# A change to a kernel

A Trainium2 kernel in raw Bass. Each change is traced through the code before it is run; then its result is given, and at the end why.

## The inputs

From the reference program:

~~~python
D_MODEL = 2048
BATCH = 1
SEQ = 512
DEPTH = 1
DEC_BATCH = 8
DEC_SEQ = 8
PAST_LEN = 1024
PAGE_SIZE = 128
HEAD_DIM = 128
POOL_WINDOWS = (2, 4, 8, 16)
POOL_GROUPS = len(POOL_WINDOWS)
POOL_GROUP_WIDTH = D_MODEL // 16
POOL_WIDTH = POOL_GROUPS * POOL_GROUP_WIDTH
POOL_STATE = max(POOL_WINDOWS) - 1
FOX_HEADS = D_MODEL // 256
FOX_WIDTH = FOX_HEADS * HEAD_DIM
MEM_HEADS = 4
MEM_WIDTH = MEM_HEADS * HEAD_DIM
N_MEM = 256
N_BRANCH = 3
IN_COLS = POOL_WIDTH + 3 * FOX_WIDTH + FOX_HEADS + MEM_WIDTH + N_BRANCH * D_MODEL
Q_BLOCK = 128
FORGET_BIAS = 3.0
PEER_HEADS = 8
PEER_N_KEYS = 128
PEER_N_EXPERTS = PEER_N_KEYS * PEER_N_KEYS
PEER_KEY_DIM = 256
PEER_HALF = PEER_KEY_DIM // 2
PEER_TOPK = 16
PEER_BLOCK = 128
RMS_EPS = 1e-6
kernel_name = "pool_fox_mem_peer_hybrid_step"
F32 = jnp.float32
~~~

The reference program's inputs, by name, type and shape:

~~~text
x_prompt: float32 [1, 512, 2048]
x_sample: float32 [8, 8, 2048]
cache_k: float32 [1, 80, 128, 8, 128]
cache_v: float32 [1, 80, 128, 8, 128]
cache_logf: float32 [1, 80, 128, 8]
state_pool: float32 [1, 8, 15, 512]
cache_mem_k: float32 [1, 8, 256, 4, 128]
cache_mem_v: float32 [1, 8, 256, 4, 128]
page_table: int32 [8, 8]
mem_prompt: float32 [1, 256, 2048]
norm_mix_g: float32 [1, 2048]
w_in: float32 [1, 2048, 10248]
b_f: float32 [1, 8]
pool_w: float32 [1, 4, 128, 128]
pool_scale: float32 [1, 512]
mem_norm_g: float32 [1, 2048]
w_mem_k: float32 [1, 2048, 512]
w_mem_v: float32 [1, 2048, 512]
w_up_pool: float32 [1, 512, 2048]
w_up_fox: float32 [1, 1024, 2048]
w_up_mem: float32 [1, 512, 2048]
w_out: float32 [1, 2048, 2048]
norm_ffn_g: float32 [1, 2048]
w_peer_q: float32 [1, 2048, 2048]
peer_subkeys: float32 [1, 8, 2, 128, 128]
peer_u: float32 [1, 16384, 2048]
peer_v: float32 [1, 16384, 2048]
norm_final_g: float32 [2048]
~~~

## The kernel

This version passes the check below. Parts that the changes do not touch are left out, as marked.

~~~python
import numpy as np
from contextlib import ExitStack
import concourse.bass as bass
from concourse import mybir
F32, F32R, I32, U32 = mybir.dt.float32, mybir.dt.float32r, mybir.dt.int32, mybir.dt.uint32
ACT, ALU, AX = mybir.ActivationFunctionType, mybir.AluOpType, mybir.AxisListType
D = 2048
P = 128
KC = D // P
T_P, T_S = 512, 64
T = T_P + T_S
DB, DT = 8, 8
# ... lines 13 to 21 left out
PH, PK, PTOP, NKEY = 8, 16, 16, 128
NEXP = PH * PTOP
N_EXPERTS = NKEY * NKEY
NTILE = N_EXPERTS // P
GRP = 8
TB, TPB = T - P, T_P - P
ND = TB - P
NB = 4
COLS, ROWS = [ND, 0, P, 2 * P], [P, P, P, ND - 2 * P]
# ... lines 31 to 37 left out
O_IDENT, O_SMALL, O_MKT, O_MVTOK, O_GB, O_ATT, O_Z, O_R1 = 0, 512, 1536, 5632, 9728, 17920, 27168, 103200
O_X1 = O_ATT
# ... lines 40 to 42 left out
def build(nc, a):
    ctx = ExitStack()
    def at(name, shape, dtype, offset):
        return nc.alloc_sbuf_tensor_at(name, shape, dtype, offset=BASE + offset)
    live = []
    def sem(name):
        live.append(nc.alloc_semaphore(name=name))
        return live[-1]
# ... lines 51 to 54 left out
    with ctx:
        gates_dram = nc.dram_tensor("gates_scratch", [NGATE, P, TB], F32, kind="Internal").ap()
        acts_dram = nc.dram_tensor("activations_scratch", [NTILE, P, ND], F32, kind="Internal").ap()
        x1_dram = nc.dram_tensor("x1_scratch", [TB, D], F32, kind="Internal").ap()
        mem_dram = nc.dram_tensor("mem_scratch", [P, 2048], F32, kind="Internal").ap()
        route_dram = nc.dram_tensor("routes_scratch", [N_EXPERTS * ND, 1], F32, kind="Internal").ap()
# ... lines 61 to 70 left out
        g_row = at("g_row", [P, D], F32, O_GB)
        raw = at("w_raw", [P, 4, 1024], F32, O_W)
# ... lines 73 to 76 left out
        def stream_sems(tag):
            return dict(loaded=[sem(f"{tag}_w_loaded{k}") for k in range(4)], hi=sem(f"{tag}_hi_ready"), lo=sem(f"{tag}_lo_ready"),
                        mm=sem(f"{tag}_half_done"), act=sem(f"{tag}_act_drained"))
        def load_half(sp, q, j, rows):
            if j >= 4:
                sp.wait_ge(q["mm"], j - 3)
            sp.dma_start(raw[:, j % 4, :], rows).then_inc(q["loaded"][j % 4], 16)
        def hi_half(act, q, j):
            act.wait_ge(q["loaded"][j % 4], 16 * (j // 4 + 1))
            nc.scalar.activation(w_hi[:, j % 4, :], raw[:, j % 4, :], ACT.Copy).then_inc(q["hi"], 1)
        def lo_half(dve, q, j):
            dve.wait_ge(q["hi"], j + 1)
            nc.vector.tensor_tensor(w_lo[:, j % 4, :], raw[:, j % 4, :], w_hi[:, j % 4, :].bitcast(F32), ALU.subtract).then_inc(q["lo"], 1)
        def multiply_half(pe, q, par, h, x_hi, x_lo, cn, out, before=None):
# ... lines 91 to 101 left out
        def mem_norm_programs(load, x_of, x_hi, x_lo, stat, xn, ahead):
# ... lines 103 to 128 left out
            def on_dve(dve):
# ... lines 130 to 140 left out
                for b in range(2):
                    for g in range(4):
                        dve.wait_ge(s_hi, 4 * b + g + 1)
                        nc.vector.tensor_tensor(x_lo[:, 4 * g:4 * g + 4, b * P:(b + 1) * P], turned(b, g),
                                                x_hi[:, 4 * g:4 * g + 4, b * P:(b + 1) * P].bitcast(F32), ALU.subtract).then_inc(s_lo, 1)
# ... lines 146 to 172 left out
        s_ahi, s_alo, s_used = sem("first_w_hi"), sem("first_w_lo"), sem("first_w_used")
# ... lines 174 to 180 left out
        def a_hi(act, j):
            act.wait_ge(s_al[j % 8], 16 * (j // 8 + 1))
            if j >= 6:
                act.wait_ge(s_used, j - 5)
            nc.scalar.activation(wa_hi[:, j % 6, :], w_a[:, j % 8, :], ACT.Copy).then_inc(s_ahi, 1)
        def a_lo(dve, j):
            dve.wait_ge(s_ahi, j + 1)
            nc.vector.tensor_tensor(wa_lo[:, j % 8, :], w_a[:, j % 8, :], wa_hi[:, j % 6, :].bitcast(F32), ALU.subtract).then_inc(s_alo, 1)
# ... lines 189 to 202 left out
        with nc.Block() as block:
# ... lines 204 to 258 left out
            def _(dve):
# ... lines 260 to 270 left out
                def lo_out():
                    for g in range(4):
                        dve.wait_ge(s_xh, g + 1)
                        nc.vector.tensor_tensor(xf_lo[:, 4 * g:4 * g + 4, :], tps[:, g, :].rearrange("p (c t) -> p c t", c=4),
                                                xf_hi[:, 4 * g:4 * g + 4, :].bitcast(F32), ALU.subtract).then_inc(s_xlo, 1)
# ... lines 276 to 297 left out
            def _(pe):
# ... lines 299 to 313 left out
                for n in range(NM):
                    for h in range(2):
                        pe.wait_ge(q["lo"], 2 * n + h + 1)
# ... lines 317 to 328 left out
        recycle(keep=[*s_al, s_ahi, s_alo, s_used, s_vt, s_vo, s_mout])
# ... lines 330 to 339 left out
        h_first = at("h_first", [P, D], F32, O_GB)
        neg_first = at("negsel_first", [FOX, FOX, P], F32, O_GB)
# ... lines 342 to 425 left out
        with nc.Block() as block:
            @block.sync
            def _(sp):
                for j in range(4, 2 * NA):
                    if j >= 8:
                        sp.wait_ge(s_used, j - 7)
                    sp.dma_start(w_a[:, j % 8, :], a_half(j)).then_inc(s_al[j % 8], 16)
                for k in (2, 3, 0, 1):
                    sp.wait_ge(s_used, max(j for j in range(2 * NA) if j % 8 == k) + 1)
                    sp.dma_start(raw[:, k, :], half_rows("w_z", 2 * U0 + k)).then_inc(q1["loaded"][k], 16)
# ... lines 436 to 459 left out
            def _(act):
                def drain(g):
                    act.wait_ge(s_used, min(4 * g + 4, 2 * UP_A))
# ... lines 463 to 555 left out
                for n in range(KC):
                    act.wait_ge(s_used, 2 * (Q_A + n) + 2)
# ... lines 558 to 562 left out
            def _(dve):
# ... lines 564 to 571 left out
                def windows(g, w):
                    src, sh, lo = fa, 1, 1
                    while sh < w:
                        dst = fb if src is not fb else fc
                        link(nc.vector.tensor_tensor(dst[:, lo + sh - 1:PW0], src[:, lo + sh - 1:PW0], src[:, lo - 1:PW0 - sh], ALU.add))
                        src, lo, sh = dst, lo + sh, 2 * sh
                    source[g] = src, sh
                def less_self(g):
# ... lines 580 to 584 left out
                    nc.vector.tensor_tensor(pooled[:, 0:16], t16[:], u[:, 0:16], ALU.subtract)
                    nc.vector.scalar_tensor_tensor(out=pooled[:, 16:P], in0=src[:, 32:PW0], scalar=1.0 / w, in1=u[:, 16:P],
                                                   op0=ALU.mult, op1=ALU.subtract).then_inc(s_pd, 1)
# ... lines 588 to 596 left out
                def summed():
                    dve.wait_ge(s_fa, 3)
                    dve.wait_ge(s_fv, 2)
                    nc.vector.tensor_tensor(logf[:, 0:P], lf1[:], lf2[:], ALU.subtract).then_inc(s_fv, 1)
# ... lines 601 to 654 left out
                for n in range(KC):
                    par = (n + 1) % 2
                    dve.wait_ge(s_used, 2 * (UP_A + n) + 2)
# ... lines 658 to 666 left out
                for n in range(KC):
                    dve.wait_ge(s_used, 2 * (OUT_A + n) + 2)
# ... lines 669 to 689 left out
            def _(pe):
                def one(i, x, out, before=None, rows=False):
                    for h in range(2):
# ... lines 693 to 703 left out
                        last.then_inc(s_used, 1)
                def half_pair(t):
# ... lines 706 to 718 left out
                    last.then_inc(s_used, n)
# ... lines 720 to 834 left out
        for name in ("hi", "lo", "mm", "act"):
# ... lines 836 to 875 left out
        JOBS_Z, JOBS_M, JOBS_O = 158, 20, 36
        n2_p = at("negsel_p", [40, FOX, P], F32, O_GB)
        negsel_p = at("negsel_p_r", [40, FOX, P], F32R, O_GB)
        negsel_s = at("negsel_s", [DB * FOX, DB, FOX * DT], F32, O_GB + 4096)
        smask = at("smask", [FOX * DT, DB, T_S], F32, O_GB + 6144)
# ... lines 881 to 899 left out
        def take_v_row(dve, r, s_row_, s_used_, n, slot):
# ... lines 901 to 904 left out
            nc.vector.scalar_tensor_tensor(out=x1_first[:], in0=slot, scalar=dots_first[:, e:e + 1], in1=x1_first[:],
# ... lines 906 to 913 left out
        with nc.Block() as block:
# ... lines 915 to 920 left out
            def _(pool):
# ... lines 922 to 932 left out
                for k in range(8):
                    pool.dma_start(cells[k], zero[:].unsqueeze(1).to_broadcast([P, N_EXPERTS * ND // (8 * P * 512), 512])).then_inc(s_z1, 16)
# ... lines 935 to 1030 left out
            def _(dve):
# ... lines 1032 to 1044 left out
                def windows(g, w):
                    src, sh, lo = source[g]
                    while sh < w:
# ... lines 1048 to 1050 left out
                        nc.vector.tensor_tensor(dst[:, lo + sh - 1:PW], src[:, lo + sh - 1:PW], src[:, lo - 1:PW - sh], ALU.add)
                        link(nc.vector.tensor_tensor(d3[:, :, lo + sh:SW], s3[:, :, lo + sh:SW], s3[:, :, lo:SW - sh], ALU.add))
                        src, lo, sh = dst, lo + sh, 2 * sh
                    source[g] = (src, sh, lo)
                def less_self(g):
# ... lines 1056 to 1059 left out
                    nc.vector.scalar_tensor_tensor(out=pooled[:, 0:TPB], in0=src[:, 16:PW], scalar=1.0 / w, in1=u[:, 0:TPB],
                                                   op0=ALU.mult, op1=ALU.subtract)
                    nc.vector.scalar_tensor_tensor(out=pooled[:, TPB:TB].rearrange("p (b t) -> p b t", b=DB),
                                                   in0=src[:, PW:].rearrange("p (b c) -> p b c", b=DB)[:, :, 16:SW],
                                                   scalar=1.0 / w, in1=u[:, TPB:TB].rearrange("p (b t) -> p b t", b=DB),
                                                   op0=ALU.mult, op1=ALU.subtract).then_inc(s_pd, 1)
# ... lines 1066 to 1077 left out
                def sigmoid_log():
                    dve.wait_ge(s_fa, 3)
                    dve.wait_ge(s_fv, 2)
                    nc.vector.tensor_tensor(logf[:, P:T], lt1[:], lt2[:], ALU.subtract).then_inc(s_fv, 1)
# ... lines 1082 to 1096 left out
                def shift():
                    nc.vector.tensor_tensor(ebest_f[:], best_f[:], best_f[:, :, 0:1].to_broadcast([P, PH, PTOP]), ALU.subtract).then_inc(s_eb, 1)
                def unpack():
# ... lines 1100 to 1109 left out
                    nc.vector.tensor_tensor(steps_f[:, :, 1:PTOP], tidx_ff[:, :, 0, 1:PTOP], tidx_ff[:, :, 0, 0:PTOP - 1], ALU.subtract)
# ... lines 1111 to 1144 left out
                def x_low(k):
                    c0, c1 = X_PARTS[k]
                    dve.wait_ge(s_xsh, k + 1)
                    nc.vector.tensor_tensor(x_lo[:, c0:c1, :], x_t[:, c0:c1, :], x_hi[:, c0:c1, :].bitcast(F32), ALU.subtract).then_inc(s_xsl, 1)
# ... lines 1149 to 1169 left out
            def _(pe):
# ... lines 1171 to 1174 left out
                def one(i, s):
                    for h in range(2):
                        pe.wait_ge(q1["lo"], 4 * i + 2 * s + h + 1)
# ... lines 1178 to 1209 left out
        with nc.Block() as block:
# ... lines 1211 to 1229 left out
            def _(dve):
# ... lines 1231 to 1237 left out
                nc.vector.scalar_tensor_tensor(out=c2_p[32:40, :], in0=c_p[:], scalar=1.0 / SCALE, in1=c2_p[0:FOX, :].bitcast(F32),
                                               op0=ALU.mult, op1=ALU.subtract)
# ... lines 1240 to 1308 left out
        S = {c: {x: sem(f"att_{w}_{x}") for x in ("logits", "max", "negmax", "exps", "recips", "probs", "weighted", "drained")}
             for c, w in (("p", "prompt"), ("s", "sample"))}
# ... lines 1311 to 1328 left out
        with nc.Block() as block:
# ... lines 1330 to 1362 left out
            def _(dve):
                def negmax(c, n):
# ... lines 1365 to 1376 left out
                    else:
                        dve.sem_inc(q["max"], 1)
                    m = 3 if len(parts) > 1 else 0
                    nc.vector.tensor_scalar(nmax[c][:, n % 2:n % 2 + 1], stat[c][:, n % 2, m:m + 1], -SCALE, None, ALU.mult).then_inc(q["negmax"], 1)
                def normalise(c, n):
# ... lines 1382 to 1388 left out
                    else:
                        dve.sem_inc(q["recips"], 1)
# ... lines 1391 to 1473 left out
            def _(pe):
# ... lines 1475 to 1489 left out
                def keys_item(item):
# ... lines 1491 to 1501 left out
                    if item == k_items[u][-1]:
                        pe.wait_ge(s_ku, j + 1)
                        pe.sem_inc(S["s"]["logits"], 1)
# ... lines 1505 to 1508 left out
                def keys_pair(u, k):
# ... lines 1510 to 1513 left out
                    if k < 0:
                        for b in range(2):
                            for g in range(2):
                                r0, half = b * 64 + 32 * g, slice(32 * g, 32 * g + 32)
                                dst = s_logits[2][r0:r0 + 32, 0:T_S]
                                nc.tensor.matmul(dst, ident[0:64, half], smask[:, 2 * u + b, :], start=True, stop=False, tile_position=(0, r0))
                                nc.tensor.matmul(dst, negsel_s[:, 2 * u + b, half],
# ... lines 1521 to 1566 left out
                def values_item(item):
# ... lines 1568 to 1577 left out
                    if u >= PAIRS:
# ... lines 1579 to 1583 left out
                        if done:
                            pe.wait_ge(s_vu, j + 1)
                            pe.sem_inc(S["s"]["weighted"], 1)
# ... lines 1587 to 1632 left out
        g_in = at("g_in", [P, 2, 3, TB], F32, O_GB)
        tmp = at("merge_tmp", [P, 2, TB], F32, O_GB + 24 * TB)
# ... lines 1635 to 1646 left out
        O_T = O_X1 + NB * D * 4
        x1 = at("x1", [P, NB, D], F32, O_X1)
# ... lines 1649 to 1664 left out
        with nc.Block() as block:
            @block.sync
            def _(sp):
                for j in range(2 * KC):
                    load_half(sp, q3, j, half_rows("w_up", j))
                for j in range(4):
                    sp.wait_ge(q3["mm"], 2 * KC - 3 + j)
                    sp.dma_start(raw[:, j, :], half_rows("w_out", j)).then_inc(q4["loaded"][j], 16)
# ... lines 1673 to 1675 left out
            def _(pool):
# ... lines 1677 to 1686 left out
                for b in range(NB):
                    pool.dma_start(x1[0:ROWS[b], b, :], a["x"][P + COLS[b]:P + COLS[b] + ROWS[b], :]).then_inc(s_xl, 16)
# ... lines 1689 to 1694 left out
            def _(act):
# ... lines 1696 to 1701 left out
                def squares(n):
# ... lines 1703 to 1711 left out
                    for b in range(NB):
                        last = nc.scalar.activation(junk[0:ROWS[b], n % 2, b, :], x1[0:ROWS[b], b, n * P:(n + 1) * P], ACT.Square,
# ... lines 1714 to 1739 left out
            def _(dve):
                def branches(g):
                    dve.wait_ge(s_bh, g + 1)
                    nc.vector.tensor_tensor(bt_lo[:, 4 * g:4 * g + 4, :], b_t[:, 4 * g:4 * g + 4, :],
                                            bt_hi[:, 4 * g:4 * g + 4, :].bitcast(F32), ALU.subtract).then_inc(s_bl, 1)
# ... lines 1745 to 1757 left out
                def merge_lo(n):
                    dve.wait_ge(s_mh, n + 1)
                    nc.vector.tensor_tensor(m_lo[:, n, :], merged[:], m_hi[:, n, :].bitcast(F32), ALU.subtract).then_inc(s_ml, 1)
                def added(n):
# ... lines 1762 to 1764 left out
                    dst = x1[:, 0:3, n * P:(n + 1) * P]
                    nc.vector.tensor_tensor(dst, tps[:, n % 4, 0:3 * P].rearrange("p (b t) -> p b t", b=3), dst, ALU.add)
                    dst = x1[0:ROWS[3], 3, n * P:(n + 1) * P]
# ... lines 1768 to 1798 left out
            def _(pe):
                for n in range(KC):
# ... lines 1801 to 1804 left out
                    for h in range(2):
                        pe.wait_ge(q3["lo"], 2 * n + h + 1)
# ... lines 1807 to 1810 left out
                def turn_out(n):
# ... lines 1812 to 1814 left out
                    for b in range(NB):
                        last = nc.tensor.transpose(tps[0:ROWS[b], n % 4, b * P:(b + 1) * P], mo[:, n % 2, COLS[b]:COLS[b] + ROWS[b]], ident[:])
                    last.then_inc(s_ot, 1)
                for n in range(KC):
                    for h in range(2):
                        pe.wait_ge(q4["lo"], 2 * n + h + 1)
# ... lines 1821 to 1839 left out
        wide_hi = [at("w_hi_a", [P, 2, 1024], F32R, O_W + 16384), at("w_hi_b", [P, 2, 1024], F32R, O_X1 + D * 4)]
        wide_lo = [at("w_lo_a", [P, 2, 1024], F32R, O_W + 24576), at("w_lo_b", [P, 2, 1024], F32R, O_X1 + 2 * D * 4)]
        q6 = stream_sems("peer")
        def slot(j):
            k = j % 4
            return wide_hi[k // 2][:, k % 2, :], wide_lo[k // 2][:, k % 2, :]
        def split_hi(act, i, s, q):
            for h in range(2):
                j = 2 * s + h
                act.wait_ge(q["loaded"][j % 4], 16 * (i + j // 4 + 1))
                act.wait_ge(q["mm"], 4 * i + j + 1)
                nc.scalar.activation(slot(j)[0], raw[:, j % 4, :], ACT.Copy).then_inc(q["hi"], 1)
        def split_lo(dve, i, s, q):
            for h in range(2):
                j = 2 * s + h
                dve.wait_ge(q["hi"], 4 * i + j + 1)
                hi, lo = slot(j)
                nc.vector.tensor_tensor(lo, raw[:, j % 4, :], hi.bitcast(F32), ALU.subtract).then_inc(q["lo"], 1)
        def multiply_table(par, h, cn, q, before=None):
            for c in range(8):
                cc = 8 * h + c
                if before:
                    before(cc)
                wh, wl = (w[:, c * P:(c + 1) * P] for w in slot(2 * par + h))
# ... lines 1864 to 1871 stand in the diff
                sp.dma_start(raw[:, j, :], half_rows(name, j)).then_inc(q["loaded"][j], 16)
        NQ = 2 * PH
        NCAND = 80
        NS_ = NQ + NTILE
        NGAT, NSCT = NEXP, 5 * NEXP // 2
        HSCT = NSCT // PH
        QCOLS = [TB - P + P // 2, 0, P, 2 * P]
        JOBS_U = NEXP * 2 - JOBS_Z - JOBS_M - JOBS_O
        eidx = at("eidx", [P, NB, NEXP], I32, O_MKT)
        route = at("route", [P, NB, NEXP], I32, O_MKT + NB * NEXP * 4)
        gate = at("gate", [P, NB, NEXP], F32, O_MKT + 2 * NB * NEXP * 4)
        wts = at("weights", [P, NGAT], F32, O_MKT + 3 * NB * NEXP * 4)
        iota = at("iota16", [P, PTOP], F32, O_MKT + 3 * NB * NEXP * 4 + 512)
        tok = at("token", [P, 8], F32, O_MKT + 3 * NB * NEXP * 4 + 576)
        SUMS = 4
        gsum = at("gate_sums", [P, SUMS, 3, PTOP], F32, O_MKT + 3 * NB * NEXP * 4 + 640)
        hrow = tps[:].rearrange("p a c -> p (a c)")
        place = [O_X1]
# ... lines 1890 to 1898 left out
        assert place[0] <= O_X1 + D * 4
        place = [O_X1 + 3 * D * 4]
# ... lines 1901 to 1915 left out
        same = then("same_expert", [P, 3, PTOP, 3 * PTOP], F32)
        sk = then("sk", [P, 2, 2, NKEY], F32)
        a_out = then("a_out", [P, 2, ND], F32)
        dots = then("dots", [P, NGAT], F32)
        assert place[0] <= O_ZT
        rows_at = [O_R1T, O_R2T, O_GB, O_T, O_ZT]
        NROW = len(rows_at)
        ring = [at(f"ring{k}", [P, D], F32, o) for k, o in enumerate(rows_at)]
        q7 = stream_sems("peerv")
        s_con = sem("peer_constants")
        s_nm, s_nrt, s_nr, s_nd = (sem(f"ffn_norm_{x}") for x in ("mean", "root", "rstd", "diagonal"))
        s_nt, s_nhi, s_nlo = (sem(f"ffn_norm_{x}") for x in ("chunk_turned", "chunk_hi", "chunk_lo"))
        s_skl = [sem(f"subkeys_loaded{k}") for k in range(2)]
        s_sco, s_cop, s_lst, s_tk = (sem(f"topk_{x}") for x in ("scores", "scores_copied", "lists_done", "chain"))
        s_eb, s_ex, s_head = (sem(f"topk_{x}") for x in ("best_shifted", "exps", "head_done"))
        s_hr, s_wts, s_geld = sem("h_row_ready"), sem("first_weights_ready"), sem("gates_applied")
# ... lines 1932 to 1942 stand in the diff
        U_IN = GROUP - 2
        def stripe(s):
            g, r = divmod(s, GROUP)
            if g < PH:
                return ("q", 2 * g + r) if r < 2 else ("u", U_IN * g + r - 2)
            return "u", s - NQ
        HEAD_STEPS = {4: ("list0",), 5: ("list1",), 6: ("list2",), 7: ("list3",), 8: ("candidates", "choose0"),
                      9: ("choose1",), 10: ("choose2", "choose3"), 11: ("shift",), 12: ("unpack",), 13: ("look_up0",), 14: ("look_up1",),
                      15: ("number", "weigh"), 16: ("sums0", "sums1"), 17: ("sums2",)}
# ... lines 1952 to 1959 stand in the diff
                for name in names:
                    plan.setdefault(GROUP * h + r, []).append((h, name))
        exp_at = {s + 1: h for s in plan for h, name in plan[s] if name == "shift"}
# ... lines 1963 to 1980 stand in the diff
            for kind, by in (("u", u_rows_by), ("v", v_rows_by)):
                n0 = sum(k == kind for k, _ in order)
                order += [(kind, n) for n in range(n0, by(s))]
            taken_by[s] = len(order)
        order += [("u", n) for n in range(u_rows_by(NS_ - 1), NGAT)] + [("v", n) for n in range(v_rows_by(NS_ - 1), JOBS_U)]
        NROWS = len(order)
        LAST_U = max(n for n, (kind, _) in enumerate(order) if kind == "u")
        def taken_in(q):
            s = sum(q >= taken_by[s] for s in range(NS_))
            if s == NS_:
                return 2 * NS_
            q0 = taken_by[s - 1] if s else 0
            return 2 * s + (q - q0 >= (taken_by[s] - q0) // 2)
        AHEAD = 6
# ... lines 1995 to 2001 stand in the diff
            def half(j, k):
                kind, n = stripe(j // 2)
                row = (2 * n + j % 2) * P
                sp.dma_start(raw[:, k, :], a["w_pq" if kind == "q" else "w_peer_u"][row:row + P, :]).then_inc(q6["loaded"][k], 16)
            first_halves(sp, "w_pq", q6)
            subkeys(0)
            subkeys(1)
            sp.dma_start(iota[:], a["iota16"]).then_inc(s_con, 16)
            sp.dma_start(tok[:], a["token"]).then_inc(s_con, 16)
            for j in range(4, 2 * GROUP * PH):
                h, r = divmod(j, 2 * GROUP)
                if r == 0 and h >= 2:
                    sp.wait_ge(s_sco, 2 * (h - 1))
                    subkeys(h)
                sp.wait_ge(q6["lo"], j - 3)
                half(j, j % 4)
            w = a["w_peer_u"]
            with sp.Fori(U_IN * PH // 2, NTILE // 2) as i:
                for k in range(4):
                    sp.wait_ge(q6["lo"], 4 * i + k + 2 * NQ - 3)
                    sp.dma_start(raw[:, k, :], w[bass.ds((4 * i + k) * P, P), :]).then_inc(q6["loaded"][k], 16)
            early_cells = route_dram.rearrange("(n p t) o -> n p (t o)", p=P, t=ND)
            sp.wait_ge(s_head, PH)
            for t_ in range(2):
                sp.wait_ge(s_st[t_], 16 * GRP // 2)
            sp.wait_ge(s_sct, 16 * NSCT)
# ... lines 2028 to 2036 stand in the diff
                n, b = (h * PTOP + r // 2, 1 + r % 2) if r < 2 * PTOP else (h * PTOP + r - 2 * PTOP, 3)
                if r == 0:
                    pool.wait_ge(s_head, h + 1)
                    if x:
                        pool.wait_ge(s_sct, 16 * x)
                pool.indirect_dma_start(route_dram, bass.IndirectOffsetOnAxis(ap=route[:, b, n:n + 1], axis=0),
                                        gsum[:, h % SUMS, b - 1, n % PTOP:n % PTOP + 1], None).then_inc(s_sct, 16)
            def gather(q):
                kind, n = order[q]
                if q >= NROW:
                    pool.wait_ge(s_used, q - NROW + 1)
                elif q == 2:
                    pool.wait_ge(s_hr, 1)
                elif q == 3:
# ... lines 2051 to 2056 left out
            for b in range(NB):
                pool.dma_start(x1_dram[COLS[b]:COLS[b] + ROWS[b], :], x1[0:ROWS[b], b, :]).then_inc(s_park, 16)
            x = q = 0
            for half in range(2 * NS_):
                asked = sum(at_ <= half for at_ in ask_at)
                if half and (q < asked or x < scatters_by(half)):
                    pool.wait_ge(q6["mm"], 4 + half)
                while q < asked or x < scatters_by(half):
# ... lines 2065 to 2067 left out
                    if x < scatters_by(half):
# ... lines 2069 to 2071 left out
        def table_u_scalar(act):
            def drain_q(s, n):
                h = n // 2
                act.wait_ge(q6["mm"], 2 * s + 6)
                if h:
                    act.wait_ge(s_sco, 2 * h)
                nc.scalar.activation(qp[:, n % 2, 0:ND], acc[:, s % 2, 0, 0:ND], ACT.Copy)
                nc.scalar.activation(qp[:, n % 2, ND:TB + P // 2], acc[:, s % 2, 0, COLS[3]:TB], ACT.Copy).then_inc(q6["act"], 1)
            def drain_u(s, tile):
                par = tile % 2
                act.wait_ge(q6["mm"], 2 * s + 6)
                if tile >= 2:
                    act.wait_ge(s_st[par], 16 * (tile // 2))
                nc.scalar.activation(a_out[:, par, :], acc[:, s % 2, 0, 0:ND], ACT.Gelu).then_inc(q6["act"], 1)
                act.wait_ge(q6["act"], s + 3)
# ... lines 2087 to 2104 left out
            split_hi(act, 0, 0, q6)
# ... lines 2106 to 2108 left out
            for s in range(NS_ + 1):
                if 0 < s < NS_:
                    split_hi(act, s // 2, s % 2, q6)
                if s in exp_at:
                    exps(exp_at[s])
                if s == NS_:
                    act.wait_ge(s_used, LAST_U + 1)
                    nc.scalar.activation(dots[:], dots[:], ACT.Gelu).then_inc(s_gel, 1)
                    for k in range(2):
                        act.wait_ge(q7["loaded"][k], 16)
                        act.wait_ge(q6["mm"], 2 * (NS_ - 2) + 6)
                        nc.scalar.activation(slot(k)[0], raw[:, k, :], ACT.Copy).then_inc(s_vhi, 1)
# ... lines 2121 to 2126 left out
                if s % GROUP == 3 and s // GROUP < PH:
                    copy_scores(s // GROUP)
        def table_u_vector(dve):
# ... lines 2130 to 2141 left out
            def shift():
                nc.vector.tensor_tensor(ebest[:], best[:], best[:, :, 0:1].to_broadcast([P, NB, PTOP]), ALU.subtract).then_inc(s_eb, 1)
            def unpack(h):
# ... lines 2145 to 2151 left out
                nc.vector.tensor_tensor(steps_a[:, :, 1:PTOP], tidx_f[:, :, 0, 1:PTOP], tidx_f[:, :, 0, 0:PTOP - 1], ALU.subtract)
# ... lines 2153 to 2164 left out
            def number(h):
                link(nc.vector.scalar_tensor_tensor(out=eid_f[:], in0=part[:, 0], scalar=float(NKEY), in1=part[:, 1], op0=ALU.mult, op1=ALU.add))
                nc.vector.tensor_copy(eidx[:, :, 16 * h:16 * h + 16], eid_f[:]).then_inc(s_num, 1)
                link(nc.vector.scalar_tensor_tensor(out=route[:, :, 16 * h:16 * h + 16], in0=eid_f[:], scalar=float(ND),
                                                    in1=tok[:, 0:NB].unsqueeze(2).to_broadcast([P, NB, PTOP]), op0=ALU.mult, op1=ALU.add))
                link(nc.vector.scalar_tensor_tensor(out=route[UP, 3, 16 * h:16 * h + 8], in0=eid_f[UP, 3, 8:16], scalar=float(ND),
                                                    in1=tok[UP, 3:4].to_broadcast([P // 2, 8]), op0=ALU.mult, op1=ALU.add))
            def weigh(h):
# ... lines 2173 to 2177 left out
                if h >= SUMS:
                    dve.wait_ge(s_sct, 16 * HSCT * (h - SUMS + 1))
# ... lines 2180 to 2182 left out
            def add_same(h, part_no):
# ... lines 2184 to 2186 left out
                if h0 < h:
                    n = min(3, h - h0) * PTOP
                    c0 = h0 * PTOP
                    link(nc.vector.tensor_tensor(same[:, :, :, 0:n], eid_f[:, 1:4, :].unsqueeze(3).to_broadcast([P, 3, PTOP, n]),
                                                 eidx[:, 1:4, c0:c0 + n].unsqueeze(2).to_broadcast([P, 3, PTOP, n]), ALU.is_equal))
                    link(nc.vector.tensor_tensor(same[:, :, :, 0:n], same[:, :, :, 0:n],
                                                 gate[:, 1:4, c0:c0 + n].unsqueeze(2).to_broadcast([P, 3, PTOP, n]), ALU.mult))
                    link(nc.vector.reduce_sum(psum_[:], same[:, :, :, 0:n], AX.X))
# ... lines 2195 to 2197 left out
            def add_last(k):
                h = PH - 1
                old = [x[:, 1:4, PTOP * k:PTOP * (k + 1)].unsqueeze(2).to_broadcast([P, 3, PTOP, PTOP]) for x in (eidx, gate)]
                link(nc.vector.tensor_tensor(same[:, :, :, 0:PTOP], eid_f[:, 1:4, :].unsqueeze(3).to_broadcast([P, 3, PTOP, PTOP]), old[0], ALU.is_equal))
                link(nc.vector.tensor_tensor(same[:, :, :, 0:PTOP], same[:, :, :, 0:PTOP], old[1], ALU.mult))
                link(nc.vector.reduce_sum(psum_[:], same[:, :, :, 0:PTOP], AX.X))
# ... lines 2204 to 2206 left out
            def step(h, name):
                if name.startswith("same"):
# ... lines 2209 to 2227 left out
            def row(q):
# ... lines 2229 to 2231 left out
                if kind == "u":
                    nc.vector.scalar_tensor_tensor(out=ring[k][:], in0=ring[k][:], scalar=1.0, in1=hrow,
                                                   op0=ALU.mult, op1=ALU.mult, accum_out=dots[:, n:n + 1]).then_inc(s_used, 1)
                    return
                e = JOBS_Z + JOBS_M + JOBS_O - NEXP + n
                if q:
                    dve.wait_ge(s_used, q)
                nc.vector.scalar_tensor_tensor(out=x1_first[:], in0=ring[k][:], scalar=dots_first[:, e:e + 1], in1=x1_first[:],
                                               op0=ALU.mult, op1=ALU.add).then_inc(s_used, 1)
            def chunk_lo(c):
                dve.wait_ge(s_nhi, c + 1)
                nc.vector.scalar_tensor_tensor(out=h_lo[:, c, :], in0=tps[:, c % 4, 0:TB], scalar=g_col[:, c:c + 1], in1=h_hi[:, c, :].bitcast(F32),
                                               op0=ALU.mult, op1=ALU.subtract).then_inc(s_nlo, 1)
# ... lines 2245 to 2251 left out
            split_lo(dve, 0, 0, q6)
            for c in range(KC):
                chunk_lo(c)
            for s in range(NS_):
                if s:
                    split_lo(dve, s // 2, s % 2, q6)
                if s == 1:
                    dve.wait_ge(s_nlo, KC)
                    nc.vector.scalar_tensor_tensor(out=hrow, in0=x1[:, 0, :], scalar=rstd2[:, 0:1], in1=g_row[:],
                                                   op0=ALU.mult, op1=ALU.mult).then_inc(s_hr, 1)
                    dve.wait_ge(s_hr, 1)
                    dve.wait_ge(s_con, 32)
                    nc.vector.tensor_scalar(tok[UP, 3:4], tok[UP, 3:4], float(P // 2), None, ALU.subtract)
                    nc.vector.memset(first[:, 0:1], 0.0)
                    nc.vector.tensor_scalar(first[:, 1:8], iota[:, 1:8], 8.0, 8.0, ALU.mult, ALU.add)
                    link(nc.vector.tensor_scalar(first[:, 8:16], iota[:, 8:16], 64.0, None, ALU.add))
                q0 = taken_by[s - 1] if s else 0
                early = q0 + (taken_by[s] - q0) // 2
                for q in range(q0, early):
                    row(q)
                for h, name in plan.get(s, ()):
                    step(h, name)
                for q in range(early, taken_by[s]):
                    row(q)
            for q in range(taken_by[NS_ - 1], NROWS):
# ... lines 2277 to 2285 stand in the diff
                    pe.wait_ge(q6["lo"], 2 * s + h + 1)
                    if h == 0:
                        pe.wait_ge(q6["act"], s + 1)
                    multiply_table(s % 2, h, TB if stripe(s)[0] == "q" else ND, q6)
            def scores(h):
                pe.wait_ge(q6["act"], GROUP * h + 4)
                pe.wait_ge(s_skl[h % 2], 16 * (h // 2 + 1))
                if h:
                    pe.wait_ge(s_cop, 2 * h)
                for b in range(NB):
                    for p in range(2):
                        c0 = b % 2 * 256 + p * NKEY
                        last = nc.tensor.matmul(acc[:, b // 2, 1, c0:c0 + NKEY], qp[:, p, QCOLS[b]:QCOLS[b] + P], sk[:, h % 2, p, :],
                                                start=True, stop=True)
                    if b % 2:
                        last.then_inc(s_sco, 1)
            def turn_chunk(c):
                if c >= 4:
                    pe.wait_ge(s_nlo, c - 3)
                for b in range(NB):
                    if c == 0:
                        pe.wait_ge(s_nd, b + 1)
                    last = nc.tensor.matmul(tps[:, c % 4, COLS[b]:COLS[b] + ROWS[b]], x1[0:ROWS[b], b, c * P:(c + 1) * P],
                                            diag[0:ROWS[b], b, 0:ROWS[b]], start=True, stop=True)
                last.then_inc(s_nt, 1)
            def first_stripe(h, cc):
                if cc == 8 * h:
                    pe.wait_ge(q6["lo"], h + 1)
                turn_chunk(cc + 2) if cc + 2 < KC else None
                pe.wait_ge(s_nlo, cc + 1)
            pe.sem_inc(q6["mm"], 4)
            pe.sem_inc(q6["act"], 2)
            turn_chunk(0)
            turn_chunk(1)
            for h in range(2):
                multiply_table(0, h, TB, q6, before=lambda cc: first_stripe(h, cc))
            for g in range(PH):
                for r in range(3):
                    if g or r:
                        one(GROUP * g + r)
                scores(g)
                one(GROUP * g + 3)
                with pe.Fori(GROUP // 2 * g + 2, GROUP // 2 * (g + 1)) as i:
                    for s in range(2):
                        for h in range(2):
                            pe.wait_ge(q6["lo"], 4 * i + 2 * s + h + 1)
                            if h == 0:
                                pe.wait_ge(q6["act"], 2 * i + s + 1)
                            multiply_table(s, h, ND, q6)
            with pe.Fori(GROUP // 2 * PH, NS_ // 2) as i:
                for s in range(2):
                    for h in range(2):
                        pe.wait_ge(q6["lo"], 4 * i + 2 * s + h + 1)
                        if h == 0:
                            pe.wait_ge(q6["act"], 2 * i + s + 1)
                        multiply_table(s, h, ND, q6)
        q7["dve"] = sem("peerv_out_added")
        s_ulast = sem("weights_done")
        def behind_table_u(eng, stored=False):
            eng.wait_ge(q6["mm"], 2 * NS_ + 4)
            eng.wait_ge(s_ulast, 1)
            if stored:
                for k in range(2):
                    eng.wait_ge(s_st[k], 16 * NTILE // 2)
        s_g3, s_b3 = sem("final_g_loaded"), sem("x1_block3_reloaded")
        NG = NTILE // GRP
        t_hi = at("tile_hi", [P, 2 * GRP, ND], F32R, O_R1)
        t_lo = at("tile_lo", [P, 2 * GRP, ND], F32R, O_R1 + 2 * GRP * ND * 4)
        ring_v = at("ring_v", [P, 2, D], F32, O_R1 + 4 * GRP * ND * 4)
        out_t = at("out_t", [P, KC, ND], F32, O_T)
        O_AG = O_T + KC * ND * 4
        ag = at("act_and_gate", [P, 2, 2, ND], F32, O_AG)
# ... lines 2358 to 2364 stand in the diff
        s_clr = sem("out_cleared")
        s_vgat = [sem(f"v_row_gathered{k}") for k in range(2)]
        s_vused, s_stg, s_ptick = sem("v_row_used"), sem("v_index_staged"), sem("v_tick")
        s_q0, s_m0, s_t0, s_r0, s_y0 = (sem(f"first_final_{x}") for x in ("squared", "mean", "root", "rstd", "normed"))
        s_yf = sem("first_y_stored")
        def table_v_sync(sp):
            w = a["w_peer_v"]
            def load_tile(tile, par):
                sp.dma_start(ag[:, par, 0, :], acts_dram[bass.ds(tile, 1), :, :].rearrange("o p t -> p (o t)")).then_inc(s_ag[par], 16)
                sp.dma_start(ag[:, par, 1, :], route_dram.rearrange("(n t) o -> n (t o)", t=ND)[bass.ds(tile * P, P), :]).then_inc(s_ag[par], 16)
            behind_table_u(sp, stored=True)
            def tile_of(i, k):
                sp.wait_ge(s_hm, 2 * i + k + GRP - 1)
                load_tile(2 * i + k + GRP, k)
            def halves(i, k):
                sp.wait_ge(q7["lo"], 4 * i + k - 3)
# ... lines 2381 to 2388 stand in the diff
                    if k % 2:
                        tile_of(i, k // 2)
            sp.dma_start(g_row[:], a["norm_final_g"].rearrange("(o d) -> o d", o=1).to_broadcast([P, D])).then_inc(s_g3, 16)
            sp.dma_start(x1[0:ROWS[3], 3, :], x1_dram[COLS[3]:COLS[3] + ROWS[3], :]).then_inc(s_b3, 16)
            with sp.Fori((NTILE - GRP) // 2, NTILE // 2) as i:
                for k in range(4):
                    halves(i, k)
            sp.wait_ge(s_y0, 1)
            sp.dma_start(a["y"][0:P, :], x1_first[:]).then_inc(s_yf, 16)
        def table_v_gpsimd(pool):
            pool.sem_inc(s_vused, 2)
            pool.sem_inc(s_hl, 2)
            pool.wait_ge(s_early6, 32)
            for t_ in range(2, GRP, 2):
                nc.gpsimd.tensor_tensor(early_a[:, t_ - 2, :], early_a[:, t_ - 2, :], early_g[:, t_ - 2, :], ALU.mult).then_inc(s_he, 1)
            behind_table_u(pool, stored=True)
            def product(tile, par, loads):
                pool.wait_ge(s_ag[par], 32 * loads)
                pool.wait_ge(s_hl, tile + 1)
                nc.gpsimd.tensor_tensor(hf[:, par, :], ag[:, par, 0, :], ag[:, par, 1, :], ALU.mult).then_inc(s_hm, 1)
            def gather(n, s):
                nc.gpsimd.tensor_copy(stage_e[:, s, 0:1], eidx[:, 0, bass.ds(n, 1)] if not isinstance(n, int) else eidx[:, 0, n:n + 1]).then_inc(s_stg, 1)
                pool.wait_ge(s_stg, n + 1)
                pool.sem_inc(s_ptick, 1)
# ... lines 2413 to 2418 left out
            pool.sem_inc(s_hm, GRP)
# ... lines 2420 to 2434 left out
        def sweep(eng, before, split, after, beside, start=None):
# ... lines 2436 to 2466 left out
        def early_tile(t_):
            return early_t[:, t_, 0:1, :] if t_ < 2 else early_a[:, t_ - 2:t_ - 1, :]
# ... lines 2469 to 2473 left out
        def table_v_scalar(act):
            act.wait_ge(q6["mm"], 2 * NS_ + 4)
            act.sem_inc(q7["hi"], 2)
# ... lines 2477 to 2479 left out
            def before(i, s, par, j, build, first):
                if build:
                    act.wait_ge(q7["mm"], 4 * first + 4)
# ... lines 2483 to 2485 left out
                    nc.scalar.activation(tps[:].rearrange("p a c -> p (a c)"), x1_first[:], ACT.Square, accum_out=ss2[:, 4:5]).then_inc(s_q0, 1)
                elif n == 1:
                    act.wait_ge(s_m0, 1)
                    nc.scalar.activation(ms2[:, 4:5], ms2[:, 4:5], ACT.Sqrt).then_inc(s_t0, 1)
            sweep(act, before, lambda i, s: split_hi(act, i, s, q7), lambda *_: None, beside, lambda: None)
        def table_v_vector(dve):
            def rest(tile, par, dst, hi):
                dve.wait_ge(s_hh, tile + 1)
                nc.vector.tensor_tensor(dst, hf[:, par:par + 1, :], hi.bitcast(F32), ALU.subtract).then_inc(s_hl, 1)
            def first_rest(t_):
                dve.wait_ge(s_hh, t_ + 1)
                nc.vector.tensor_tensor(t_lo[:, t_:t_ + 1, :], early_tile(t_), t_hi[:, t_:t_ + 1, :].bitcast(F32), ALU.subtract).then_inc(s_hl, 1)
            dve.wait_ge(s_early, 64)
            for t_ in range(2):
                nc.vector.tensor_tensor(early_t[:, t_, 0, :], early_t[:, t_, 0, :], early_t[:, t_, 1, :], ALU.mult).then_inc(s_hd, 1)
# ... lines 2501 to 2508 stand in the diff
                dve.wait_ge(s_clr, 4)
                dve.wait_ge(s_xback, 16)
            def after(i, s, par, j, build):
                if build:
                    sl = slot_of(s, par, j)
                    rest(2 * i + s + GRP, s, t_lo[:, sl, :], t_hi[:, sl, :])
                dve.wait_ge(s_vgat[s], 16 * i + 16)
                dve.wait_ge(s_vused, 2 * i + s + 2)
                w = wts[:, bass.ds(2 * i + s, 1)] if not isinstance(i, int) else wts[:, 2 * i + s:2 * i + s + 1]
                nc.vector.scalar_tensor_tensor(out=x1[:, 0, :], in0=ring_v[:, s, :], scalar=w, in1=x1[:, 0, :],
                                               op0=ALU.mult, op1=ALU.add).then_inc(s_vused, 1)
                for h in range(2):
                    dve.wait_ge(q7["mm"], 4 * i + 2 * s + h + 5)
                    dst = out_t[:, bass.ds(4 * j + 2 * s + h, 1), :] if not isinstance(j, int) else out_t[:, 4 * j + 2 * s + h:4 * j + 2 * s + h + 1, :]
                    nc.vector.tensor_tensor(dst, acc[:, s, h:h + 1, 0:ND], dst, ALU.add).then_inc(q7["dve"], 1)
# ... lines 2524 to 2534 left out
            sweep(dve, lambda *_: None, lambda i, s: split_lo(dve, i, s, q7), after, beside, sums_cleared)
        def table_v_tensor(pe):
            pe.sem_inc(q7["mm"], 4)
            pe.sem_inc(q7["dve"], 4)
            def half(gg, par, j, s, h, as_they_come=False):
                n = 2 * KC * gg + KC * par + 4 * j + 2 * s + h
                pe.wait_ge(q7["lo"], n + 1)
                pe.wait_ge(q7["dve"], n + 1)
                if not as_they_come:
                    pe.wait_ge(s_hl, 2 * GRP * gg + GRP * par + GRP + 1)
                for c in range(GRP):
                    if as_they_come:
                        pe.wait_ge(s_hl, c + 3)
                    elif c == GRP - 1:
                        pe.wait_ge(s_hl, 2 * GRP * gg + GRP * par + GRP + 2)
                    wh, wl = (w[:, c * P:(c + 1) * P] for w in slot(2 * s + h))
                    t_ = GRP * par + c
                    for p_, (l_, r_) in enumerate(((wh, t_hi), (wh, t_lo), (wl, t_hi))):
                        last = nc.tensor.matmul(acc[:, s, h, 0:ND], l_, r_[:, t_, :], start=(c == 0 and p_ == 0),
                                                stop=(c == GRP - 1 and p_ == 2))
                last.then_inc(q7["mm"], 1)
            QUARTERS = ((0, 0), (0, 1), (1, 0), (1, 1))
            for s, h in QUARTERS:
                half(0, 0, 0, s, h, as_they_come=(s, h) == (0, 0))
            with pe.Fori(1, GRP // 2) as j:
                for s, h in QUARTERS:
                    half(0, 0, j, s, h)
            with pe.Fori(0, GRP // 2) as j:
                for s, h in QUARTERS:
                    half(0, 1, j, s, h)
            with pe.Fori(1, NG // 2) as gg:
                for par in range(2):
                    with pe.Fori(0, GRP // 2) as j:
                        for s, h in QUARTERS:
                            half(gg, par, j, s, h)
# ... lines 2570 to 2598 left out
        FINAL = [(x1[:, 0, :], P, P + COLS[0])] + [(x1[0:ROWS[b], b, :], ROWS[b], P + COLS[b]) for b in (1, 2, 3)]
        s_ys = [sem(f"y_stored{k}") for k in range(2)]
        with nc.Block() as block:
            @block.sync
            def _(sp):
                for b in (1, 2):
                    sp.dma_start(x1[:, b, :], x1_dram[COLS[b]:COLS[b] + P, :]).then_inc(s_back[b - 1], 16)
# ... lines 2606 to 2612 left out
            def _(pe):
                for b in range(1, 4):
                    for g in range(4):
# ... lines 2616 to 2618 left out
                        for c in range(4):
                            last = nc.tensor.transpose(tps[0:ROWS[b], g, c * P:(c + 1) * P],
                                                       out_t[:, 4 * g + c, COLS[b]:COLS[b] + ROWS[b]], ident[:])
# ... lines 2622 to 2632 left out
            def _(dve):
                def add(b):
                    r = ROWS[b]
                    dve.wait_ge({1: s_back[0], 2: s_back[1], 3: s_b3}[b], 16)
                    for g in range(4):
                        dst = x1[0:r, b, g * 512:(g + 1) * 512]
# ... lines 2639 to 2695 left out
def kernel(**inputs):
# ... lines 2697 to 2708 left out
    arrays = {
# ... lines 2710 to 2727 left out
        "w_peer_u": _half_stripes(g["peer_u"][0].T), "w_peer_v": _expert_stripes(g["peer_v"][0]),
# ... lines 2729 to 2756 left out
~~~

## The check

Each version is built for the chip and then run in the instruction-level simulator with its race detector on. The run must end, and the outputs must be finite and agree with the reference within bounds. A version can fail by a data race, a semaphore race, a deadlock, NaN or inf, wrong values, a read of memory that it has not written, or a refusal by the build. The simulator fills memory that was never written with NaN and refuses most reads of bytes that still belong to an earlier tile.

## Change 1, to the kernel above

~~~diff
--- before.py
+++ after.py
@@ -1864,8 +1864,8 @@
                 for p_, (l_, r_) in enumerate(((wh, h_hi), (wh, h_lo), (wl, h_hi))):
                     last = nc.tensor.matmul(acc[:, par, 0, 0:cn], l_, r_[:, cc, 0:cn], start=(cc == 0 and p_ == 0), stop=(cc == KC - 1 and p_ == 2))
             last.then_inc(q["mm"], 1)
-        def first_halves(sp, name, q, behind=None, halves=0):
-            for n in range(4):
+        def first_halves(sp, name, q, behind=None, halves=0, of=range(4)):
+            for n in of:
                 j = (halves + n) % 4
                 if behind:
                     sp.wait_ge(behind["lo"], halves - 3 + n)
@@ -1932,11 +1932,12 @@
         s_st = [sem(f"activations_stored{k}") for k in range(2)]
         s_gat = [sem(f"row_gathered{k}") for k in range(NROW)]
         s_num = sem("experts_numbered")
+        s_xback = sem("x1_last_reloaded")
         s_vhi, s_early, s_early6 = sem("first_v_half_hi"), sem("early_tiles_loaded"), sem("next_early_tiles_loaded")
         O_EARLY = O_ZT - 4 * ND * 4
         assert place[0] <= O_EARLY
-        early_a = at("early_activations", [P, 6, ND], F32, O_X1)
-        early_g = at("early_gates", [P, 6, ND], F32, O_X1 + 3 * D * 4)
+        early_a = at("early_activations", [P, 6, ND], F32, O_X1 + 3 * D * 4)
+        early_g = at("early_gates", [P, 6, ND], F32, O_GB)
         early_t = at("early_tiles", [P, 2, 2, ND], F32, O_EARLY)
         s_used, s_sct, s_gel = sem("row_used"), sem("gates_scattered"), sem("gelu_done")
         GROUP = 14
@@ -1952,8 +1953,8 @@
         FIRST_STEPS = {4: ("list0", "list1"), 5: ("list2", "list3"), 6: ("candidates",), 7: ("choose0", "choose1"),
                        8: ("choose2", "choose3"), 9: ("shift",), 10: ("unpack", "look_up0"), 11: ("look_up1", "number"), 12: ("weigh",)}
         LAST_STEPS = {r: names for r, names in HEAD_STEPS.items() if r < 16}
-        LAST_STEPS.update({16 + 2 * k: (f"same{k}",) for k in range(PH - 1)})
-        SUMMED = GROUP * (PH - 1) + 16 + 2 * (PH - 2)
+        LAST_STEPS.update({16 + k: (f"same{k}",) for k in range(PH - 1)})
+        SUMMED = GROUP * (PH - 1) + 16 + PH - 2
         plan = {}
         for h in range(PH):
             for r, names in (LAST_STEPS if h == PH - 1 else HEAD_STEPS if h else FIRST_STEPS).items():
@@ -1963,18 +1964,23 @@
         LAST_FREE = GROUP * (PH - 1) + 17
         LAST_ROWS = NS_ - 3
         V_FIRST = min(JOBS_U, 15)
+        U_FREE = 8 * (LAST_FREE - 18) // 7 + 2
+        REST = JOBS_U - V_FIRST - 8 + NGAT - U_FREE
+        def rest_by(s):
+            slow = (min(s, SUMMED + 1) - LAST_FREE) // 2
+            return slow if s <= SUMMED + 1 else slow + (REST - slow) * (min(s, LAST_ROWS) - SUMMED - 1) // (LAST_ROWS - SUMMED - 1)
         def u_rows_by(s):
             if s < 18:
                 return max(0, s - 14) // 2
-            return min(NGAT, 8 * (min(s, LAST_FREE) - 18) // 7 + 2 + 3 * max(0, s - LAST_FREE) // 4)
+            if s <= LAST_FREE:
+                return 8 * (s - 18) // 7 + 2
+            return min(NGAT, U_FREE + 2 * rest_by(s) // 3)
         def v_rows_by(s):
             if s < 14:
                 return min(V_FIRST, V_FIRST * (s + 1) // 14)
-            n = V_FIRST + 8 * (min(s, LAST_FREE) - 14) // (LAST_FREE - 14)
             if s <= LAST_FREE:
-                return n
-            rest = JOBS_U - n + NGAT - u_rows_by(LAST_FREE)
-            return min(JOBS_U, n + rest * (min(s, LAST_ROWS) - LAST_FREE) // (LAST_ROWS - LAST_FREE) - (u_rows_by(s) - u_rows_by(LAST_FREE)))
+                return V_FIRST + 8 * (s - 14) // (LAST_FREE - 14)
+            return V_FIRST + 8 + rest_by(s) - (u_rows_by(s) - U_FREE)
         order = []
         taken_by = {}
         for s in range(NS_):
@@ -1995,7 +2001,7 @@
         ask_at = [max(0, taken_in(q) - AHEAD) for q in range(NROWS)]
         def scatters_by(half):
             most = HSCT * (PH - 1)
-            return max(0, min(most, HSCT * (half - 36) // 29)) + max(0, min(HSCT, 7 * (half - 2 * SUMMED - 4) // 4))
+            return max(0, min(most, HSCT * (half - 36) // 29)) + max(0, min(HSCT, 10 * (half - 2 * SUMMED - 4) // 9))
         def table_u_sync(sp):
             def subkeys(h):
                 sp.dma_start(sk[:, h % 2], a["subkeys"][:, 2 * h:2 * h + 2, :]).then_inc(s_skl[h % 2], 16)
@@ -2028,9 +2034,12 @@
             for t_ in range(2):
                 sp.dma_start(early_t[:, t_, 0, :], acts_dram[t_]).then_inc(s_early, 16)
                 sp.dma_start(early_t[:, t_, 1, :], early_cells[t_]).then_inc(s_early, 16)
+            first_halves(sp, "w_peer_v", q7, behind=q6, halves=2 * NS_, of=(0, 1))
+            sp.wait_ge(s_used, NROWS)
             sp.dma_start(early_a[:], acts_dram[2:GRP].rearrange("n p t -> p n t")).then_inc(s_early6, 16)
             sp.dma_start(early_g[:], early_cells[2:GRP].rearrange("n p t -> p n t")).then_inc(s_early6, 16)
-            first_halves(sp, "w_peer_v", q7, behind=q6, halves=2 * NS_)
+            first_halves(sp, "w_peer_v", q7, behind=q6, halves=2 * NS_, of=(2, 3))
+            sp.dma_start(x1[:, 0, :], x1_dram[COLS[0]:COLS[0] + P, :]).then_inc(s_xback, 16)
         def table_u_gpsimd(pool):
             def scatter(x):
                 h, r = divmod(x, HSCT)
@@ -2277,9 +2286,6 @@
                 row(q)
             dve.wait_ge(s_gel, 1)
             nc.vector.tensor_tensor(wts[:], dots[:], gate[:, 0, :], ALU.mult).then_inc(s_ulast, 1)
-            for k in range(2):
-                dve.wait_ge(s_vhi, k + 1)
-                nc.vector.tensor_tensor(slot(k)[1], raw[:, k, :], slot(k)[0].bitcast(F32), ALU.subtract)
         def table_u_tensor(pe):
             def one(s):
                 for h in range(2):
@@ -2358,7 +2364,6 @@
         hf = at("tile_full", [P, 2, ND], F32, O_AG + 4 * ND * 4)
         stage_e = at("expert_stage", [P, 2, 8], I32, O_AG + 6 * ND * 4)
         assert O_AG + 6 * ND * 4 + 64 <= O_EARLY
-        s_xback = sem("x1_last_reloaded")
         s_ag = [sem(f"act_and_gate_loaded{k}") for k in range(2)]
         s_hm, s_hh, s_hl = sem("tile_product"), sem("tile_hi_ready"), sem("tile_lo_ready")
         s_hd, s_he = sem("first_odd_product"), sem("first_even_product")
@@ -2381,8 +2386,6 @@
                 sp.dma_start(raw[:, k, :], w[bass.ds((4 * i + k) * P, P), :]).then_inc(q7["loaded"][k], 16)
             load_tile(GRP, 0)
             load_tile(GRP + 1, 1)
-            sp.wait_ge(s_hl, GRP + 2)
-            sp.dma_start(x1[:, 0, :], x1_dram[COLS[0]:COLS[0] + P, :]).then_inc(s_xback, 16)
             with sp.Fori(1, (NTILE - GRP) // 2) as i:
                 for k in range(4):
                     halves(i, k)
@@ -2501,8 +2504,10 @@
             dve.wait_ge(s_early6, 32)
             for t_ in range(3, GRP, 2):
                 nc.vector.tensor_tensor(early_a[:, t_ - 2, :], early_a[:, t_ - 2, :], early_g[:, t_ - 2, :], ALU.mult).then_inc(s_hd, 1)
+            for k in range(2):
+                dve.wait_ge(s_vhi, k + 1)
+                nc.vector.tensor_tensor(slot(k)[1], raw[:, k, :], slot(k)[0].bitcast(F32), ALU.subtract).then_inc(q7["lo"], 1)
             dve.wait_ge(q6["mm"], 2 * NS_ + 4)
-            dve.sem_inc(q7["lo"], 2)
             for t_ in range(GRP):
                 first_rest(t_)
             def sums_cleared():
~~~

### Trace

1. Hunks in order.
- H1: `first_halves` gains `of`; touches `raw`, `q["loaded"]`, `behind["lo"]`.
- H2: `s_xback` is allocated earlier; `early_a` moves to `O_X1 + 3*D*4`, `early_g` to `O_GB`.
- H3: `LAST_STEPS` puts `same{k}` at 16+k; `SUMMED` changes.
- H4: new `U_FREE`, `REST`, `rest_by`, `u_rows_by`, `v_rows_by`; touches `order`, `ring`, `s_used`, `s_gat`.
- H5: the tail rate of `scatters_by` changes; `s_sct`.
- H6: SP splits the v halves, adds `wait_ge(s_used, NROWS)`, and takes the `x1[:, 0, :]` reload.
- H7/H10: the DVE lo split of v halves 0, 1 moves into `table_v_vector` with `then_inc(q7["lo"], 1)`; `sem_inc(q7["lo"], 2)` goes.
- H8/H9: the old `s_xback` allocation, and the old reload with its `wait_ge(s_hl, GRP + 2)`, are removed.

2. Numbers. TB=448, ND=320, NQ=16, NTILE=128, NS_=144, NGAT=128, HSCT=40, NSCT=320, JOBS_U=256-214=42. SUMMED=98+16+6=120 (was 126); LAST_FREE=115; LAST_ROWS=141.

3. Row schedule. U_FREE=8*97//7+2=112. REST=42-15-8+128-112=35.
- rest_by: 116→0, 117→1, 119→2, 121→3, 122→3+32//20=4, 131→19, 141→35.
- u: 115→112, 117→112, 119→113, 121→114, 122→114, 131→124, 141→min(128,135)=128.
- v: 115→23, 117→24, 119→24, 121→24, 122→25, 131→30, 141→23+35-16=42.
- Can v fall? `2*r//3` grows by no more than r does per step of 1 or 2, so v is monotone. It ends at JOBS_U, NROWS=170.
- Is a u row asked before its head is numbered? Head 7 `number` is at s=113. Row u112 is taken where u first reaches 113, s=119, asked 6 halves earlier, about s=116. The old code reached 113 at s=117, so the request comes later now. The wait inside `gather` is left out.

4. Scatters. Tail starts at half 244; 10*(half-244)//9 reaches 40 at half 280, within 0..287. `most`=280 is reached at half 239. Total 320, matching `wait_ge(s_sct, 16 * NSCT)`. Scatter 280 waits `s_head >= 8`, after `same6` at s=120 (half 241), while Pool stands at half 245. DVE at s=120 needs only rows already asked, so no cycle forms. `weigh(7)` at s=113 needs 160 scatters, issued by half 152.

5. `first_halves` with halves=288: n=0,1 give j=0,1 and waits 285, 286; n=2,3 give 287, 288. The waits are unchanged, only split.

6. Deadlock from `sp.wait_ge(s_used, NROWS)`? The DVE rows need Pool gathers, which wait on `q6["mm"]` and `s_used`. All u halves were issued by SP before this point. ACT at s==NS_ waits `q7["loaded"][0..1]`, issued before the new wait. DVE no longer waits `s_vhi` inside table u. The wait is satisfiable.

7. `early_g` at O_GB: 6*320*4=7680 bytes within 8192 (9728 to 17920), shared with `ring[2]` and `g_row`. `ring[2]` readers and writers are the DVE rows; each increments `s_used` on the instruction, so 170 covers them all. The later `g_row` load of `norm_final_g` in `table_v_sync` overwrites these bytes: what orders it after the readers of `early_g`? SP first passes `halves(i,k)` waits `q7["lo"] >= 4i+k-3` up to i=59. Those increments come from DVE `split_lo` in the sweep, after `first_rest(0..7)`, which wait `s_hh`, which follows the products through `s_he`/`s_hd` (lines left out). DVE's own `early_g` reads complete before later DVE increments. This closes.

8. `early_a` at O_X1+24576: x1 block 3 and the `then` region, the place `early_g` held before. Old guard: `s_head >= PH`, `s_sct`; these stay, plus `s_used`. Is `dots` overlapped? `same` (9216 bytes), `sk` and `a_out` precede `dots`, and other tensors precede `same`; `dots` starts beyond 24576+9216+2048+2560, past the 7680 bytes. New at this address: DVE writes `early_a` in place, and `early_tile` reads it until `first_rest(7)`. The x1 block 3 reload (`s_b3`) follows the same SP loop as in step 7, hence after those reads. Does `out_t` overlap? O_T=O_X1+32768, and early_a ends at O_X1+32256: no.

9. The `x1[:, 0, :]` reload, bytes O_X1 to O_X1+8192. The old wait on `s_hl` protected `early_a`, which has left. Prior users: `hrow` read at s=1, PE `turn_chunk`, the park DMA, and the first `place` group (bounded by `O_X1 + D*4`; names left out). The old `early_a` load overwrote the first 7680 bytes under weaker waits. The remaining 512 bytes are now written earlier, after `s_head >= 8`, `s_sct`, `s_used >= 170` and `q6["lo"] >= 288`, by which all top-k steps are done. Source `x1_dram` was written under `s_park`: the park reads x1, whose bytes are reused by the top-k group, `wide_hi[1]` and `ring` gathers, but the wait on `s_park` is left out. Reader: `sums_cleared` waits `s_xback >= 16` before the sweep's first `after`.

10. Moved lo split. `slot(0..1)` lo are `wide_lo[0]`, last read by PE at stripe 142, done at `mm`=4+286=290; ACT waits `2*(NS_-2)+6`=290 before incrementing `s_vhi`, and DVE waits `s_vhi`. `raw[:, k]` is not reloaded until `halves(1,k)` waits `q7["lo"] >= k+1`, now attached to the reading instruction. Values of `q7["lo"]`: 1, 2 from these, then DVE `split_lo`; one engine increments, counts unchanged.

11. Did `sem_inc(q7["lo"], 2)` after `q6["mm"] >= 292` guard something else? PE `half(0,0,0,0,0)` writes `acc[:, 0, 0]`; it follows table u in PE order and also waits `s_hl >= 3`, raised by `first_rest(0)` after the retained `dve.wait_ge(q6["mm"], 292)`. Is the ACT drain of stripe 142 from `acc[:, 0, 0]` finished? ACT's tile-hi work in `table_v_scalar` comes after all drains on the same queue, and `s_hh` precedes `s_hl`, so it is. SP's use of `q7["lo"]` sits behind `behind_table_u`, which includes `s_ulast`, still incremented by the `wts` instruction.

12. Cycle in the new DVE order? DVE waits `s_early6 >= 32` before the lo split. SP issues those loads after `s_used >= 170`, before `of=(2,3)`, needing nothing from `q7`. `s_vhi` needs `dots` Gelu and mm 290, independent of table v. Pool's `wait_ge(s_early6, 32)` comes after its last gather of table u. Both waits use the full 32, so partial counts cannot pass.

13. Forecast. No count disagrees and no cycle appears. The riskiest new accesses are the `early_g` load over `ring[2]`, closed by `sp.wait_ge(s_used, NROWS)`, and the earlier `x1[:, 0, :]` reload, ordered by the accumulated SP waits, with the `s_park` wait and the first `place` group not printed. A pass is expected; a data race is the residual risk.

Verdict before the run: it passes the check (chance of passing: 77 in 100).

### Result

The version passed the check. It also gave the right result on a Trainium2 chip.

## Why change 1 passed

A near version failed with a data race:

~~~text
RaceCondition: Single-core race (core 0)
WRITE(w_raw_54) without proper synchronization with prior op READ(w_raw_54) which is DVE instruction #2690, but this WRITE is only synchronized with DVE instructions through #2684. The current op is SDMA packets on HWDGE queue of SP (qSPDynamicHW) engines 0,1,2,3,4,5,6,7,8,9,10,11,12,13,14,15 (#896 on engine 0).
Prior Instruction I-25876 : DVE TensorTensor wait:S[first_v_half_hi]>=1 out=[dt.float32r@w_lo_a_18706_set:[[2048, 128], [1, 1024]]] in=[dt.float32@w_raw_54_set:[[4096, 128], [1, 1024]], dt.float32@w_hi_a_18704_set:[[2048, 128], [1, 1024]]] op=AluOpType.subtract 
[cut]
~~~

From that version to this one:

~~~diff
--- before.py
+++ after.py
@@ -2507,7 +2507,6 @@
             for k in range(2):
                 dve.wait_ge(s_vhi, k + 1)
-                nc.vector.tensor_tensor(slot(k)[1], raw[:, k, :], slot(k)[0].bitcast(F32), ALU.subtract)
+                nc.vector.tensor_tensor(slot(k)[1], raw[:, k, :], slot(k)[0].bitcast(F32), ALU.subtract).then_inc(q7["lo"], 1)
             dve.wait_ge(q6["mm"], 2 * NS_ + 4)
-            dve.sem_inc(q7["lo"], 2)
             for t_ in range(GRP):
                 first_rest(t_)
~~~

The weak place is `raw[:, 0:2, :]`. DVE reads it in the moved lo split, and SP reloads it in `halves(1, k)` after `sp.wait_ge(q7["lo"], 4 * i + k - 3)`, that is 1 for k=0 and 2 for k=1. The wait protects the read only if the increment marks its completion.

The Trainium skill, page "PSUM — Partial Sum Buffer", gives the rule: an increment attached to an engine instruction fires on completion, while the sequencer waits only until earlier instructions are dispatched. `.then_inc(q7["lo"], 1)` on the subtract is the line that holds.

The near version kept `dve.sem_inc(q7["lo"], 2)`. Its message names I-25876, waiting on `first_v_half_hi>=1` and reading `w_raw_54`: the k=0 split, DVE #2690. The SP write, likely `halves(1, 0)`, was synchronized only through #2684.

The kernel before the change had the same bare `sem_inc`. There SP passed `sp.wait_ge(s_hl, GRP + 2)` before the loop, and `s_hl` is raised by `first_rest`, DVE instructions later than the split; that is likely what covered it. This change removes that wait, so the attached increment now carries the order. The changed version also ran correctly on a chip; no chip result is shown for the near version (not run).

The trace in hindsight. Step 10 decided it: `halves(1,k)` waits `q7["lo"] >= k+1`, "now attached to the reading instruction". The numbers recount correctly.

Step 7 is false in "`ring[2]` readers and writers are the DVE rows": Pool's `gather` fills the ring too; that each row's `s_used` increment follows its gather rests on a wait in `row` that is left out. Step 9 tied the removed `s_hl` wait to `early_a` alone and missed that it likely also guarded `raw`. Step 9 also lists `ring` gathers among the reusers of x1's bytes, which the printed offsets do not support: `O_GB` lies before x1, `O_T` starts where x1 ends, `O_ZT` lies past the `then` group, and `O_R1T` and `O_R2T` are not printed. Step 8 names only DVE as writing `early_a` in place; Pool's products in `table_v_gpsimd` write it too. Step 13 ranked `early_g` and the `x1` reload above `raw`, where the near version raced.

Steps 3, 4, 7, 8, 9 and 11 rested on left-out lines (the `gather` waits, `s_head`, `s_hh`, `s_park`, both `place` groups). The pass settles those doubts for the race detector.

To carry over. When a wait is removed from a DMA-issuing engine ahead of a buffer reload, list every buffer that the wait covered, and for each that a compute instruction reads check that the remaining semaphore is raised by `then_inc` on that instruction or on a later compute instruction of its engine, or behind a wait that covers it, not by a standalone `sem_inc` behind it with no covering wait or drain between.
